# A change to a kernel

A Trainium2 kernel in raw Bass. Each change is traced through the code before it is run; then its result is given, and at the end why.

## The inputs

From the reference program:

~~~python
D_MODEL = 1024
BATCH = 1
SEQ = 1024
DEPTH = 1
DEC_BATCH = 8
DEC_SEQ = 4
PAST_LEN = 256
PAGE_SIZE = 128
MIX_WIDTH = D_MODEL
M_HEADS = 4
M_HEAD_DIM = MIX_WIDTH // 2 // M_HEADS
M_WIDTH = M_HEADS * M_HEAD_DIM
M_CHUNK = 64
A_HEADS = 8
A_HEAD_DIM = (MIX_WIDTH - M_WIDTH) // A_HEADS
A_WIDTH = A_HEADS * A_HEAD_DIM
IDX_HEADS = 8
IDX_DIM = 64
TOPK_MAX = 256
Q_BLOCK = 128
ROPE_THETA = 500000.0
ROT_FRACTION = 4
D_FF = -(-8 * D_MODEL // (3 * 256)) * 256
ALPHA = (2 * DEPTH) ** 0.25
BETA = (8 * DEPTH) ** -0.25
LN_EPS = 1e-5
IN_SPLITS = (M_WIDTH, M_WIDTH, M_WIDTH, M_WIDTH, M_HEADS, M_HEADS,
             A_WIDTH, A_WIDTH, A_WIDTH,
             IDX_HEADS * IDX_DIM, IDX_DIM, IDX_HEADS)
IN_DIM = sum(IN_SPLITS)
kernel_name = "hymba_mlstm_dsa_deepnorm_step"
_drawn_inputs = setup_inputs
def setup_inputs(seed: int = 0) -> dict:
    key = jax.random.key(seed)
    ks = jax.random.split(key, 24)
    n_pages = PAST_LEN // PAGE_SIZE
    n_used = DEC_BATCH * n_pages
    n_pool = n_used + n_used // 4
    nrm = lambda k, shape, scale: jax.random.normal(k, shape, jnp.float32) * scale
    f_bias = jnp.linspace(3.0, 6.0, M_HEADS, dtype=jnp.float32)
    b_gate = jnp.concatenate([nrm(ks[10], (DEPTH, M_HEADS), 0.1),
                              f_bias[None, :] + nrm(ks[11], (DEPTH, M_HEADS), 0.1)], axis=-1)
    return {
        "x_prompt": nrm(ks[0], (BATCH, SEQ, D_MODEL), 1.0),
        "x_sample": nrm(ks[1], (DEC_BATCH, DEC_SEQ, D_MODEL), 1.0),
        "cache_k": nrm(ks[2], (DEPTH, n_pool, PAGE_SIZE, A_HEADS, A_HEAD_DIM), 1.0),
        "cache_v": nrm(ks[3], (DEPTH, n_pool, PAGE_SIZE, A_HEADS, A_HEAD_DIM), 1.0),
        "cache_kidx": nrm(ks[4], (DEPTH, n_pool, PAGE_SIZE, IDX_DIM), 1.0),
        "state_C": nrm(ks[5], (DEPTH, DEC_BATCH, M_HEADS, M_HEAD_DIM, M_HEAD_DIM), 0.1),
        "state_n": nrm(ks[6], (DEPTH, DEC_BATCH, M_HEADS, M_HEAD_DIM), 0.1),
        "state_m": nrm(ks[7], (DEPTH, DEC_BATCH, M_HEADS), 1.0),
        "page_table": jax.random.permutation(ks[8], n_pool)[:n_used].reshape(DEC_BATCH, n_pages).astype(jnp.int32),
        "w_in": nrm(ks[9], (DEPTH, D_MODEL, IN_DIM), D_MODEL ** -0.5),
        "b_gate": b_gate,
        "w_out": nrm(ks[12], (DEPTH, MIX_WIDTH, D_MODEL), MIX_WIDTH ** -0.5 * BETA),
        "ln1_g": 1.0 + nrm(ks[13], (DEPTH, D_MODEL), 0.05),
        "ln1_b": nrm(ks[14], (DEPTH, D_MODEL), 0.02),
        "w_gate": nrm(ks[15], (DEPTH, D_MODEL, D_FF), D_MODEL ** -0.5),
        "w_up": nrm(ks[16], (DEPTH, D_MODEL, D_FF), D_MODEL ** -0.5),
        "w_down": nrm(ks[17], (DEPTH, D_FF, D_MODEL), D_FF ** -0.5 * BETA),
        "ln2_g": 1.0 + nrm(ks[18], (DEPTH, D_MODEL), 0.05),
        "ln2_b": nrm(ks[19], (DEPTH, D_MODEL), 0.02),
    }
def setup_inputs(seed=0):
    import zlib
    import numpy as np
    out = dict(_drawn_inputs(seed))
    spreads = {}
    factors = {'ln1_b': 2.748, 'ln2_b': 2.846}
    for name, (base, spread) in spreads.items():
        noise = np.random.default_rng([zlib.crc32(name.encode()), seed]).standard_normal(out[name].shape)
        drawn = base * np.exp(spread * noise) if base else spread * noise
        out[name] = __import__('jax').numpy.asarray(drawn.astype(out[name].dtype))
    for name, factor in factors.items():
        out[name] = (out[name] * factor).astype(out[name].dtype)
    return out
~~~

## The kernel

This version passes the check below. Parts that the changes do not touch are left out, as marked.

~~~python
import concourse.bass as bass
from concourse import mybir
from contextlib import ExitStack
F32 = mybir.dt.float32
F32R = mybir.dt.float32r
I32 = mybir.dt.int32
ALU = mybir.AluOpType
ACT = mybir.ActivationFunctionType
P = 128
D = 1024
KD = D // P
SEQ = 1024
NB, NT = 8, 4
SMP = NB * NT
T = SEQ + SMP
TILES = SEQ // P + 1
LAST = TILES - 1
CH = T // 3
MH = 4
# ... lines 20 to 23 left out
SC_W = PAST + SMP
# ... lines 25 to 40 left out
def rows(i):
    return SMP if i == LAST else P
def build(nc, x_prompt, x_sample, cache_k, cache_v, cache_kidx, state_C, state_n, state_m, page_table,
# ... lines 44 to 49 left out
    with ctx:
        def sem(name):
            return ctx.enter_context(nc.semaphore(name))
        arena_base = -(-nc.sbuf_base // 32) * 32
        ctx.enter_context(nc.sbuf_tensor("arena", [P, ARENA], F32))
        top = [0]
        def put(name, word, n, dt=F32):
            return nc.alloc_sbuf_tensor_at(name, [P, n], dt, offset=arena_base + 4 * word)[:, :]
        def take(n, name="buffer"):
            word = -(-top[0] // 8) * 8
            top[0] = word + n
            assert top[0] <= ARENA, top[0]
            return put(name, word, n)
        sq = take(6 * P).rearrange("p (c n) -> p c n", n=P)
        ident, causal, causal_t, ones = (sq[:, c, :] for c in range(4))
        expand = sq[0:SMP, 4:6, :]
        rope = take(TILES * 32).rearrange("p (i c n) -> p i c n", c=2, n=16)
        small = take(64 + SMP * 2)
        wsel_mask = small[:, 0:64].rearrange("p (g n) -> p g n", g=2)
        new_mask, new_mask_t = small[0:SMP, 64:96], small[0:SMP, 96:128]
        crow = take(T + MH * P)
        not_first = crow[0:MH, 0:T]
        head_row = crow[0:MH, T:T + MH * P].rearrange("q (h n) -> q h n", h=MH)
        iw = take(TILES * AH).rearrange("p (i h) -> p i h", h=AH)
        wcol = take(2)
        wsel = take(2 * SMP).rearrange("p (g n) -> p g n", g=2)
        gate_b = take(2)
        ptab = ctx.enter_context(nc.sbuf_tensor("ptab", [1, NB * PAGES], I32))
        m8 = take(32)
        scd = take(SC_W)
        qbd = take(NB * 4 * SMP).rearrange("p (q b n) -> p q b n", q=4, b=NB)
        gates = take(2 * T).rearrange("p (w t) -> p w t", w=2)
        mixT = take(8 * T, "mixT").rearrange("p (k t) -> p k t", t=T)
        mixT_at = top[0] - 8 * T
        qT = mixT[:, 4:8, :]
        after_mix = top[0]
        kT_flat = take(4 * T, "kT")
        kT_at = top[0] - 4 * T
        kT = kT_flat.rearrange("p (k t) -> p k t", t=T)
        mkT_flat = take(4 * T, "mkT")
        mkT_at = top[0] - 4 * T
        mkT = mkT_flat.rearrange("p (k t) -> p k t", t=T)
        iqT = take(4 * T, "iqT").rearrange("p (k t) -> p k t", t=T)
        iqT_at = top[0] - 4 * T
        moT = iqT
        kiT = take(T, "kiT")
        kiT_at = top[0] - T
        widths = [(i + 1) * P for i in range(TILES - 1)]
        score_flat = take(sum(widths[FIRST_SPARSE:]), "scores")
        score_at = top[0] - sum(widths[FIRST_SPARSE:])
# ... lines 100 to 103 left out
        stage_flat = take(STG * HALF, "stage")
        stage_at = top[0] - STG * HALF
        stage = stage_flat.rearrange("p (s n) -> p s n", s=STG)
        ropet = take(AH // 2 * 32)
        work0 = -(-top[0] // 8) * 8
        top[0] = work0
        PARTS = [(0, 0), (0, 1), (1, 0)]
        XS0 = (ARENA - 2 * KD * T) // 8 * 8
        assert work0 + 16 * KD <= XS0
        xs1 = put("xT_split", XS0, 2 * KD * T, F32R).rearrange("p (s k t) -> p s k t", s=2, k=KD)
        wsplit = [put(f"w_split{u}", at, 2 * KD * HALF, F32R).rearrange("p (s k n) -> p s k n", s=2, k=KD)
                  for u, at in enumerate((mixT_at, mkT_at))]
        wraw = [put(f"w_unit{u}", at, KD * HALF).rearrange("p (k n) -> p k n", k=KD)
                for u, at in enumerate((kT_at + 2048, iqT_at))]
        wsm = put("w_small", kT_at, KD * 80).rearrange("p (k n) -> p k n", k=KD)
        wsm_s = put("w_small_split", kT_at + KD * 80, 2 * KD * NSM, F32R).rearrange("p (s k n) -> p s k n", s=2, k=KD)
        wgate_s = put("w_gates_split", work0, 2 * KD * 8, F32R).rearrange("p (s k n) -> p s k n", s=2, k=KD)
        fstage = put("feature_stage", iqT_at + 2048, FST * CH).rearrange("p (s n) -> p s n", s=FST)
        xin = score_flat[:, 0:3 * D].rearrange("p (s n) -> p s n", s=3)
        kix = put("index_pages", mixT_at + 4 * T, 2048).rearrange("p (j n) -> p j n", n=P)
        kix_flat = kix.rearrange("p j n -> p (j n)")
        kixT = put("index_pages_turned", mixT_at + 4 * T + 2048, 2048).rearrange("p (j n) -> p j n", n=P)
        relu = kT_flat[:, 0:4 * 512].rearrange("p (s n) -> p s n", s=4)
        relud = relu[:, 0:2, 0:SC_W]
        top[0] = work0
        v_tm = take(TILES * AW).rearrange("p (i n) -> p i n", n=AW)
        mv_tm = take(TILES * 512).rearrange("p (i n) -> p i n", n=512)
        work1 = top[0]
        PS = [ctx.enter_context(nc.psum_tensor(f"bank{i}", [P, 512], F32)) for i in range(8)]
# ... lines 133 to 192 left out
        def tile_cols(i):
            return slice(i * P, i * P + rows(i))
        n_sparse = LAST - FIRST_SPARSE
        top[0] = work1
        masked = take(2 * SEQ).rearrange("p (s n) -> p s n", s=2)
        probT = take(2 * SEQ).rearrange("p (s j n) -> p s j n", s=2, j=LAST)
        att_out = take(2 * AW).rearrange("p (s n) -> p s n", s=2)
        kraw_at = top[0]
        kraw = take(2 * PAGES * AW).rearrange("p (s j n) -> p s j n", s=2, j=PAGES)
        prob_s = take(SC_W)
        probT_s = take(3 * P).rearrange("p (j n) -> p j n", n=P)
        negmax = take(4)
        rowsum = take(2 * AH).rearrange("p (s h) -> p s h", s=2)
        rinv = take(2 * AH).rearrange("p (s h) -> p s h", s=2)
# ... lines 207 to 209 left out
        kT_new = put("kT_new", stage_at + 1568, 4 * SMP).rearrange("p (q n) -> p q n", q=4)
# ... lines 211 to 303 left out
        def dve_attention(dve):
# ... lines 305 to 309 left out
            dve.tensor_copy(kT_new, kT[:, :, SEQ:T]).then_inc(dense_ready, 1)
            dve.wait_ge(dense_ready, 4)
            dve.wait_ge(masks_done, n_sparse + 1)
            for what, n in schedule:
                if what == "scores":
# ... lines 315 to 327 left out
                    if nc_ == 2:
                        dve.scalar_tensor_tensor(out=m8[:, 2:3], in0=m8[:, 0:1], scalar=1.0, in1=m8[:, 1:2],
                                                 op0=ALU.mult, op1=ALU.max).then_inc(neg_step, 1)
# ... lines 331 to 333 left out
                    dve.tensor_scalar(negmax[:, n % 2:n % 2 + 1], m8[:, 2:3], -(AD ** -0.5), None, ALU.mult)\
# ... lines 335 to 343 left out
                if 1 <= n <= N2 and steps2[n - 1][1] == AH - 1:
                    o = order[steps2[n - 1][0]]
                    dve.wait_ge(att_values, n)
                    dve.reciprocal(rinv[:, o % 2, :], rowsum[:, o % 2, :]).then_inc(dense_ready, 1)
# ... lines 348 to 350 left out
                    dve.tensor_tensor(att_out[:, o % 2, :].rearrange("p (h n) -> p h n", h=AH),
                                      PS[6][:, :].rearrange("p (h n) -> p h n", h=AH),
                                      rinv[:, o % 2, :].unsqueeze(2).to_broadcast([P, AH, AD]), ALU.mult)\
                        .then_inc(att_scaled, 1)
        def act_attention(act):
            for what, n in schedule:
# ... lines 357 to 366 left out
                if n < N2:
# ... lines 368 to 372 left out
                    act.activation(probT[:, n % 2, 0:k, :],
                                   PS[4][:, 0:k * P].rearrange("p (j n) -> p j n", n=P), ACT.Copy).then_inc(att_left, 1)
                if n >= 2 and steps2[n - 2][1] == AH - 1:
                    i = steps2[n - 2][0]
                    act.wait_ge(att_oT, order[i] + 1)
                    act.activation(qT[:, :, tile_cols(i)], PS[7][:, :].rearrange("p (k n) -> p k n", k=4), ACT.Copy)\
                        .then_inc(att_put, 1)
        def sp_attention(sp):
# ... lines 381 to 390 left out
            for n, dst in enumerate((mkT, mixT[:, 0:4, :], moT)):
# ... lines 392 to 420 left out
        def pe_samples(pe):
# ... lines 422 to 425 left out
            for g in range(2):
                S = PS[4 + g]
                pe.wait_ge(masks_done, n_sparse + 1)
                pe.matmul(S[:, 0:SC_W], expand[:, g, :], scd[0:SMP, :], start=True, stop=False, skip_group_check=True)
# ... lines 430 to 453 left out
                pe.transpose(PS[2][0:SMP, PAGES * P:3 * P], prob_s[:, PAST:SC_W], ident).then_inc(smp_turned, 1)
                pe.wait_ge(smp_put, g + 1)
                pe.wait_ge(vpage_in[g], 16 * PAGES * 4)
                for b4 in range(4):
                    for q in range(4):
                        o = PS[6 + g][:, (4 * b4 + q) * SMP:(4 * b4 + q + 1) * SMP]
                        cols, hp = slice(32 * b4, 32 * b4 + 32), slice(q * P, (q + 1) * P)
                        for j in range(PAGES):
                            pe.matmul(o, vpage[g][:, b4, j, hp], probT_s[:, j, cols], start=(j == 0), stop=False)
                        mm = pe.matmul(o, v_tm[0:SMP, LAST, hp], probT_s[0:SMP, 2, cols], start=False, stop=True)
                    mm.then_inc(smp_values, 1)
        def act_samples(act):
            act.wait_ge(att_turned, turned_before[N2])
            for g in range(2):
                for b4 in range(4):
                    b = 4 * g + b4
                    for j in range(PAGES):
# ... lines 471 to 473 left out
                        act.activation(kpT[:, b % 2, :, j * P:(j + 1) * P],
                                       PS[(PAGES * b + j) % 2][:, :].rearrange("p (q n) -> p q n", q=4), ACT.Copy)\
# ... lines 476 to 482 left out
                act.activation(probT_s[:, 0:2, :], PS[2][:, 0:2 * P].rearrange("p (j n) -> p j n", j=2), ACT.Copy)
                act.activation(probT_s[0:SMP, 2, :], PS[2][0:SMP, 2 * P:3 * P], ACT.Copy).then_inc(smp_put, 1)
        def dve_samples(dve):
            for g in range(2):
# ... lines 487 to 491 left out
                dve.tensor_scalar(negmax[:, 2:3], m8[:, 0:1], -(AD ** -0.5), None, ALU.mult).then_inc(smp_mask, 1)
                dve.wait_ge(smp_exp, g + 1)
                dve.reciprocal(m8[:, 1:2], negmax[:, 3:4]).then_inc(smp_step, 1)
                dve.wait_ge(smp_step, 3 * g + 2)
                dve.tensor_scalar(prob_s, prob_s, m8[:, 1:2], None, ALU.mult).then_inc(smp_norm, 1)
                dve.wait_ge(smp_values, 4 * (g + 1))
                for h in range(AH):
                    lo = 64 * (h % 2)
                    src = PS[6 + g][lo:lo + 64, :].rearrange("p (b q n) -> p b q n", b=4, q=4)
                    c = dve.tensor_copy(qT[lo:lo + 64, h // 2, SEQ + 16 * g:SEQ + 16 * g + 16]
                                        .rearrange("p (b t) -> p b t", b=4), src[:, :, h // 2, NT * h:NT * h + NT])
                c.then_inc(smp_step, 1)
            dve.wait_ge(smp_step, 6)
        CK = TILES
# ... lines 506 to 513 stand in the diff
        st = put("weighted_scores", kT_at + 3 * T, T)
        c_smp = put("c_sample", score_at, 2 * NB * P).rearrange("p (s b n) -> p s b n", s=2, b=NB)
        kw = put("mk_weighted", score_at + 2048, LAST * P).rearrange("p (c n) -> p c n", c=LAST)
        kw_smp = put("mk_weighted_sample", score_at + 3072, NB * P).rearrange("p (b n) -> p b n", b=NB)
        top[0] = work0 + 3 * T
        acol = take(CK * MH, "a_columns").rearrange("p (c h) -> p c h", h=MH)
        qn = take(SMP, "q_times_n")
        n_all = take(NB * MH + MH, "n_columns")
        n_rows = take(P, "n_rows_in")
        n_out = take(P, "n_rows_out")
        assert top[0] <= work0 + LAST * AW
        a_row, g_row = gates[0:MH, 0, :], gates[0:MH, 1, :]
        lf, ig = g_row, a_row
        b_row = put("b_row", kiT_at, T)[0:MH, :]
        m_row = put("m_row", stage_at + 512, T)[0:MH, :]
        m_prev = put("m_before", stage_at + 1696 + 16, LAST + NB)
        log_one = put("log_one", stage_at + 1736, 1)
        m_in, nst_in = sem("m_in"), sem("nst_in")
        c_in = [sem(f"c_in{s}") for s in range(2)]
        row_step, row_act = sem("row_step"), sem("row_act")
        mp_zero = sem("mp_zero")
        a_turned, a_put = sem("a_turned"), sem("a_put")
        bc_filled, bc_freed = sem("bc_filled"), sem("bc_freed")
        wt_arg, wt_exp, qg_done, qn_done = sem("wt_arg"), sem("wt_exp"), sem("qg_done"), sem("qn_done")
# ... lines 538 to 543 stand in the diff
        ROWS_DONE = 3 + NB + 3
        def sp_rows(sp):
            sp.wait_ge(row_step, 3 + NB)
            sp.dma_start(m_prompt[0, 0, :].rearrange("(h n) -> h n", n=1), m_row[:, SEQ - 1:SEQ]).then_inc(m_stored, 16)
            sp.dma_start(m_sample[0].rearrange("b h -> h b"),
                         m_row[:, SEQ:T].rearrange("h (b t) -> h b t", b=NB)[:, :, NT - 1],
                         allow_slow_non_contiguous=True).then_inc(m_stored, 16)
        def sp_mlstm(sp):
            sp.wait_ge(smp_values, 4)
            def load_c(h):
                sp.dma_start(c_smp[:, h % 2, :, :], state_C[0, :, h].rearrange("b d e -> d b e"))\
# ... lines 555 to 558 left out
            for h in range(MH):
                sp.wait_ge(cs_done, 6 * h + 4)
                sp.dma_start(C_prompt[0, 0, h], state[:, LAST - 1, 0:P]).then_inc(cp_stored, 16)
# ... lines 562 to 568 left out
            sp.dma_start(n_sample[0].rearrange("b h d -> (b h) d"), n_out[0:NB * MH, :]).then_inc(n_stored, 16)
            sp.dma_start(n_prompt[0, 0], n_out[NB * MH:NB * MH + MH, :]).then_inc(n_stored, 16)
        def sp_mlstm_end(sp):
            sp.wait_ge(n_stored, 32)
            sp.wait_ge(m_stored, 32)
            sp.wait_ge(cp_stored, 16 * MH)
            for s in range(2):
                sp.wait_ge(c_stored[s], 32)
        def dve_rows(dve):
# ... lines 578 to 582 left out
            dve.scalar_tensor_tensor(out=b_row, in0=lf, scalar=-1.0, in1=lf, op0=ALU.mult, op1=ALU.max)\
# ... lines 584 to 588 left out
            dve.tensor_tensor_scan(b_row, not_first, lf, 0.0, ALU.mult, ALU.add)
            dve.tensor_tensor_scan(m_row[:, 0:SEQ], lf[:, 0:SEQ], ig[:, 0:SEQ], 0.0, ALU.add, ALU.max)\
                .then_inc(row_step, 1)
            dve.wait_ge(m_in, 16)
            for b in range(NB):
                c = slice(SEQ + NT * b, SEQ + NT * b + NT)
# ... lines 595 to 598 left out
            dve.tensor_copy(m_prev[0:MH, 1:LAST],
                            m_row[:, 0:SEQ].rearrange("h (c t) -> h c t", t=P)[:, 0:LAST - 1, P - 1])
# ... lines 601 to 604 left out
            dve.tensor_tensor(g_row[:, 0:SEQ].rearrange("h (c t) -> h c t", t=P),
                              b_row[:, 0:SEQ].rearrange("h (c t) -> h c t", t=P),
                              m_prev[0:MH, 0:LAST].unsqueeze(2).to_broadcast([MH, LAST, P]), ALU.add)
            dve.tensor_tensor(g_row[:, SEQ:T].rearrange("h (c t) -> h c t", t=NT),
                              b_row[:, SEQ:T].rearrange("h (c t) -> h c t", t=NT),
# ... lines 610 to 616 left out
        def act_columns(act):
            act.wait_ge(a_turned, 1)
            act.activation(acol[:, 0:LAST, :], PS[3][:, 0:LAST * MH].rearrange("p (c h) -> p c h", h=MH), ACT.Copy)
            act.activation(acol[0:SMP, LAST, :], PS[3][0:SMP, LAST * MH:CK * MH], ACT.Copy)
            act.activation(n_all[:, 0:NB * MH], PS[3][:, 64:64 + NB * MH], ACT.Copy).then_inc(a_put, 1)
# ... lines 622 to 633 left out
        def pe_mlstm(pe):
# ... lines 635 to 641 left out
            def scores(h, s):
# ... lines 643 to 646 left out
                for i, c in enumerate(range(4 * s, min(4 * s + 4, CK))):
                    r = rows(c)
                    pe.matmul(PS[2][0:r, i * P:i * P + r], mkT[:, h, tile_cols(c)], mixT[:, h, tile_cols(c)],
# ... lines 650 to 652 left out
            def updates(h, s):
                pe.wait_ge(kw_done, 3 * h + s + 1)
                hs_ = slice(h * P, (h + 1) * P)
                for i in range(2):
# ... lines 657 to 664 left out
                            mm = pe.matmul(bank[:, (2 * e + 1) * P:(2 * e + 2) * P], kw[:, c, :], ones, start=True, stop=True)
                    else:
                        for b in range(4):
                            mm = pe.matmul(bank[:, b * P:(b + 1) * P], kw_smp[0:SMP, 4 * i + b, :], mv_tm[0:SMP, LAST, hs_],
                                           start=True, stop=True)
                    mm.then_inc(u_ps, 1)
            def outputs(h, s):
                w = 3 * h + s
                hs_ = slice(h * P, (h + 1) * P)
                num, den = PS[6], PS[7]
# ... lines 675 to 681 stand in the diff
                              skip_group_check=True)
                    for i in range(4):
                        c = 4 * s + i
                        o, q = slice(i * P, (i + 1) * P), qg[:, h % 2, tile_cols(c)]
                        pe.matmul(num[:, o], mv_tm[:, c, hs_], st[:, tile_cols(c)], start=True, stop=(c == 0),
                                  skip_group_check=True)
                        if c:
                            pe.matmul(num[:, o], state[:, c - 1, 0:P], q, start=False, stop=True, skip_group_check=True)
                            mm = pe.matmul(den[:, o], state[:, c - 1, P:2 * P], q, start=False, stop=(i == 3),
                                           skip_group_check=True)
                else:
# ... lines 693 to 695 left out
                    pe.matmul(num[:, 0:SMP], mv_tm[0:SMP, LAST, hs_], st[0:SMP, SEQ:T], start=True, stop=False,
                              skip_group_check=True)
                    for b in range(NB):
                        c = SEQ + NT * b
                        pe.matmul(num[:, NT * b:NT * b + NT], c_smp[:, h % 2, b, :], qg[:, h % 2, c:c + NT],
                                  start=False, stop=True, skip_group_check=True)
                    pe.matmul(den[:, 0:SMP], ones[0:SMP, :], st[0:SMP, SEQ:T], start=True, stop=False)
                    pe.matmul(den[:, 0:SMP], ones, qn, start=False, stop=True)
                    for b in range(NB):
                        mm = pe.matmul(den[:, P + b:P + b + 1], kw_smp[0:SMP, b, :], ones[0:SMP, 0:1], start=True, stop=True)
                mm.then_inc(nd_ps, 1)
# ... lines 707 to 732 left out
        def act_mlstm(act):
            def spread(h, part):
                if h >= 2 and part == 0:
                    act.wait_ge(h_done, 3 * (h - 1))
                    act.wait_ge(cs_done, 6 * (h - 1))
                    act.wait_ge(qg_done, h - 1)
                for c in range(3):
                    n = 9 * h + 3 * part + c
                    act.wait_ge(bc_filled, n + 1)
                    act.activation(sets[h % 2][part][:, c * CH:(c + 1) * CH], PS[n % 2][:, 0:CH],
                                   (ACT.Copy, ACT.Exp, ACT.Exp)[part], scale=(1.0, 1.0, -1.0)[part]).then_inc(bc_freed, 1)
            def weights(h):
                wt = sets[h % 2][0]
# ... lines 746 to 751 left out
            def keys(h, s):
                wt, w = sets[h % 2][0], 3 * h + s
                act.wait_ge(st_ps, w + 1)
                if h:
                    act.wait_ge(u_ps, 6 * (h - 1) + 2 * s + 2)
                    act.wait_ge(nd_ps, 3 * h)
                if s < 2:
                    for i in range(4):
                        c = 4 * s + i
                        e = act.activation(kw[:, c, :], PS[3][:, i * P:(i + 1) * P], ACT.Copy,
                                           scale=wt[:, (c + 1) * P - 1:(c + 1) * P])
                else:
                    for b in range(NB):
# ... lines 765 to 770 stand in the diff
            weights(0)
            for h in range(MH):
                for s in range(3):
# ... lines 774 to 791 stand in the diff
                else:
                    pool.wait_ge(nd_ps, 3 * h)
                pool.tensor_tensor(qn.rearrange("p (b t) -> p b t", b=NB),
# ... lines 795 to 803 stand in the diff
        def dve_mlstm(dve):
            def argument(h):
                wt = sets[h % 2][0]
                dve.wait_ge(bc_freed, 9 * h + 3)
                dve.tensor_tensor(wt[:, 0:SEQ].rearrange("p (c t) -> p c t", t=P),
                                  wt[:, 0:SEQ].rearrange("p (c t) -> p c t", t=P),
                                  causal_t.unsqueeze(1).to_broadcast([P, LAST, P]), ALU.add)
                dve.tensor_tensor(wt[0:SMP, SEQ:T], wt[0:SMP, SEQ:T], new_mask_t, ALU.add).then_inc(wt_arg, 1)
            def weigh(h, s):
                w = 3 * h + s
                dve.wait_ge(st_ps, w + 1)
                dve.wait_ge(wt_exp, h + 1)
                if w >= 3:
                    dve.wait_ge(nd_ps, w - 2)
                r, cols = (P, slice(4 * s * P, (4 * s + 4) * P)) if s < 2 else (SMP, slice(SEQ, T))
                dve.tensor_tensor(st[0:r, cols], PS[2][0:r, 0:cols.stop - cols.start], sets[h % 2][0][0:r, cols], ALU.mult)\
                    .then_inc(st_done, 1)
            def carry(h, s):
                gb = sets[h % 2][1]
                for i in range(2):
# ... lines 824 to 826 left out
                    if s < 2:
                        for e in range(2):
                            c = 4 * s + 2 * i + e
                            if c == 0:
                                if h:
                                    dve.wait_ge(nd_ps, 3 * h)
                                    dve.wait_ge(cp_stored, 16 * h)
                                u = dve.tensor_copy(state[:, 0, :], bank[:, 0:2 * P])
                            else:
                                dve.wait_ge(cs_step, LAST * h + c)
                                u = dve.scalar_tensor_tensor(
                                    out=state[:, c, :], in0=state[:, c - 1, :], scalar=gb[:, (c + 1) * P - 1:(c + 1) * P],
                                    in1=bank[:, 2 * e * P:(2 * e + 2) * P], op0=ALU.mult, op1=ALU.add)
                            u.then_inc(cs_step, 1)
                        dve.wait_ge(cs_step, LAST * h + 4 * s + 2 * i + 2)
                        u = dve.tensor_copy(n_all[:, NB * MH + h:NB * MH + h + 1], state[:, c, P:P + 1])
                    else:
                        for b in range(4):
                            t = SEQ + NT * (4 * i + b) + NT - 1
                            x = c_smp[:, h % 2, 4 * i + b, :]
# ... lines 847 to 867 stand in the diff
                    dve.wait_ge(qn_done, h + 1)
# ... lines 869 to 888 stand in the diff
        gs = put("gate_up_split", GS0, 8 * KD * P, F32R).rearrange("p (u s w k n) -> p u s w k n", u=2, s=2, w=2, k=KD)
        ws = put("weight_split", WS0, 4 * KD * P, F32R)
        hs = put("hidden_split", HS0, 4 * 2 * T, F32R).rearrange("p (m s t) -> p m s t", m=4, s=2)
        y_acc = put("y_acc", 768, KD * T).rearrange("p (k t) -> p k t", t=T)
        graw = put("gate_up", 9216, 2 * KD * P).rearrange("p (w k n) -> p w k n", w=2, k=KD)
        silu = put("silu", 11264, 2 * CH).rearrange("p (s n) -> p s n", s=2)
        hidden = put("hidden", 11968, CH)
        stats = put("stats", 12320, TILES * 48).rearrange("p (i n) -> p i n", n=48)
        moments = put("moments", 12752, TILES * 2).rearrange("p (i n) -> p i n", n=2)
        rstd = put("rstd", 12776, TILES)
        gain_col, bias_col = put("gain_columns", 12792, KD), put("bias_columns", 12800, KD)
        x_tm = put("x_tm", GS0 + 4 * KD * P, TILES * D).rearrange("p (i n) -> p i n", n=D)
        y_tm = put("y_tm", GS0, TILES * D).rearrange("p (i n) -> p i n", n=D)
        wdraw = put("down_weight", WD0, 2 * D).rearrange("p (k n) -> p k n", k=2)
        os_ = put("out_weight_split", HS0, 4 * KD * P, F32R).rearrange("p (u s k n) -> p u s k n", u=2, s=2, k=KD)
        oraw = put("out_weight", HS0 + 4096, 2 * KD * P).rearrange("p (s k n) -> p s k n", s=2, k=KD)
        o_y = put("out_y", HS0 + 6144, 2 * T).rearrange("p (s t) -> p s t", s=2)
        gain, bias_ = (put(f"norm_{n}", HS0 + 4 * T + r * D, D) for r, n in enumerate(("gain", "bias")))
# ... lines 907 to 912 left out
        mix_hi, mix_lo = sem("mix_hi"), sem("mix_lo")
# ... lines 914 to 917 left out
        gu_ps, silu_done, h_made, h_step, h_hi2, h_lo2 = (sem(s) for s in (
# ... lines 919 to 936 left out
        def sp_x_back(sp):
            sp.wait_ge(mix_lo, KD)
# ... lines 939 to 944 left out
        def pe_out(pe):
            pe.sem_inc(y_ps, 6)
            pe.sem_inc(turned, 6)
            def product(j, u, first=False):
                pe.wait_ge(o_lo, j * 2 + (2 + u + 1))
                for c in range(3):
                    pe.wait_ge(y_put, j * 6 + (3 * u + c + 1))
                    for k in range(KD):
                        if first and c == 0:
                            pe.wait_ge(mix_lo, k + 1)
                        for a, b in PARTS:
                            mm = pe.matmul(PS[3 * u + c][:, 0:CH], os_[:, u, a, k, :], xs[:, b, k, c * CH:(c + 1) * CH],
                                           start=(k == 0 and (a, b) == PARTS[0]),
                                           stop=(k == KD - 1 and (a, b) == PARTS[-1]))
# ... lines 959 to 976 left out
        def act_out(act):
            act.sem_inc(y_put, 6)
            def high(j, u):
                act.wait_ge(o_in[u], j * 16 + 16)
                act.wait_ge(y_ps, j * 6 + (3 * u + 3))
                act.activation(os_[:, u, 0], oraw[:, u], ACT.Copy).then_inc(o_hi, 1)
            def empty(j, u):
                for c in range(3):
                    act.wait_ge(y_ps, j * 6 + (6 + 3 * u + c + 1))
                    if c == 0:
# ... lines 987 to 994 stand in the diff
                empty(j, 0)
                high(j + 1, 0)
                empty(j, 1)
            high(MD // 2 - 1, 1)
            empty(MD // 2 - 1, 0)
            empty(MD // 2 - 1, 1)
        def dve_out(dve):
            dve.sem_inc(added, 2)
            dve.sem_inc(o_lo, 2)
            def low(j, u):
                dve.wait_ge(o_hi, j * 2 + (u + 1))
                dve.tensor_tensor(os_[:, u, 1], oraw[:, u], os_[:, u, 0].bitcast(F32), ALU.subtract).then_inc(o_lo, 1)
            def add(j, u):
                for g in range(3):
# ... lines 1009 to 1012 left out
                        y = bank[:, :].rearrange("p (i n) -> p i n", i=4)
                    else:
                        x = x_tm[0:SMP, LAST, bass.ds(j * (2 * P) + u * P, P)]
                        y = bank[0:SMP, 0:P]
                    dve.scalar_tensor_tensor(out=x, in0=x, scalar=float(ALPHA), in1=y, op0=ALU.mult, op1=ALU.add)\
                        .then_inc(added, 1)
            def stat(j, u):
                for g in range(3):
                    dve.wait_ge(added, j * 6 + (2 + 3 * u + g + 1))
                    for i in range(4 * g, min(4 * g + 4, TILES)):
# ... lines 1023 to 1030 stand in the diff
            low(0, 1)
            dve.wait_ge(x_back, 16 * TILES)
            with dve.Fori(0, MD // 2 - 1) as j:
                add(j, 0)
                low(j + 1, 0)
                stat(j, 0)
                add(j, 1)
                low(j + 1, 1)
                stat(j, 1)
            add(MD // 2 - 1, 0)
# ... lines 1041 to 1044 left out
        def dve_x1(dve):
# ... lines 1046 to 1056 left out
            dve.reciprocal(rstd, rstd).then_inc(nm["stat"], 1)
            dve.wait_ge(nm["stat"], 3)
            for i in range(TILES + 2):
                if i < TILES:
                    r = rows(i)
                    x = x_tm[0:r, i, :]
                    dve.tensor_scalar(x, x, moments[0:r, i, 0:1], rstd[0:r, i:i + 1], ALU.subtract, ALU.mult)\
# ... lines 1064 to 1128 left out
        def pe_ffn(pe):
            def gate(g, u, first=False):
                pe.wait_ge(g_lo, g * 2 + (u + 2))
                for c in range(3):
# ... lines 1133 to 1139 left out
                    for w in range(2):
                        for k in range(KD):
                            for a, b in PARTS:
                                mm = pe.matmul(PS[2 * c + w][:, 0:CH], gs[:, u, a, w, k, :],
                                               xs[:, b, k, c * CH:(c + 1) * CH],
                                               start=(k == 0 and (a, b) == PARTS[0]),
                                               stop=(k == KD - 1 and (a, b) == PARTS[-1]))
# ... lines 1147 to 1166 left out
        def high(act, g, u):
            act.wait_ge(g_in, g * 64 + (32 * u + 32))
            act.wait_ge(gu_ps, g * 6 + (3 * u + 3))
            act.activation(gs[:, u, 0], graw, ACT.Copy).then_inc(g_hi, 1)
        def act_ffn(act):
# ... lines 1172 to 1177 left out
            def high_down(g):
                act.wait_ge(wd_in, g * 16 + 16)
                act.wait_ge(d_ps, g * (3 * MD) + 3 * MD)
                act.activation(wds[:, 0], wdraw, ACT.Copy).then_inc(wd_hi, 1)
            def body(g, last=False):
                high(act, g, 1)
                gates_(g, 0)
                if not last:
                    high(act, g + 1, 0)
# ... lines 1187 to 1191 left out
        def dve_ffn(dve):
            def hide(g, u, s):
                for c in range(3):
                    n = 3 * u + c
                    slot, cols = 2 * s + u, slice(c * CH, (c + 1) * CH)
# ... lines 1197 to 1199 left out
                    dve.tensor_tensor(hidden, silu[:, n % 2, :], PS[2 * c + 1][:, 0:CH], ALU.mult).then_inc(h_made, 1)
                    dve.wait_ge(h_made, g * 6 + (3 + n + 1))
                    dve.tensor_copy(hs[:, slot, 0, cols], hidden).then_inc(h_hi2, 1)
                    dve.wait_ge(h_hi2, g * 6 + (n + 1))
                    dve.tensor_tensor(hs[:, slot, 1, cols], hidden, hs[:, slot, 0, cols].bitcast(F32), ALU.subtract)\
# ... lines 1205 to 1215 left out
            dve.tensor_scalar(y_acc, y_acc, float(ALPHA), None, ALU.mult).then_inc(x1_scaled, 1)
# ... lines 1217 to 1223 left out
        def pool_ffn(pool):
            def low(g, u):
                pool.wait_ge(g_hi, g * 2 + (u + 1))
                pool.tensor_tensor(gs[:, u, 1], graw, gs[:, u, 0].bitcast(F32), ALU.subtract).then_inc(g_lo, 1)
# ... lines 1228 to 1232 left out
            low(0, 0)
            with pool.Fori(0, GROUPS - 1) as g:
                low(g, 1)
                low(g + 1, 0)
                low_down(g)
            low(GROUPS - 1, 1)
# ... lines 1239 to 1261 left out
        def act_y(act):
# ... lines 1263 to 1269 left out
            for c in range(3):
                for n in range(2 * BATCHES[c].start, 2 * BATCHES[c].stop):
                    i, g = divmod(n, 2)
                    act.wait_ge(nm["nT"], n + 1)
                    act.activation(y_tm[0:rows(i), i, 512 * g:512 * g + 512], PS[n % 4][0:rows(i), :], ACT.Copy)\
                        .then_inc(nm["nput"], 1)
                act.wait_ge(nm["var_in"], c + 1)
                t = slice(BATCHES[c].start, BATCHES[c].stop)
                act.activation(rstd[:, t], rstd[:, t], ACT.Sqrt).then_inc(nm["std"], 1)
                centre(BATCHES[c])
        def dve_y(dve):
# ... lines 1281 to 1283 left out
            def stat(c):
# ... lines 1285 to 1299 left out
                t = slice(BATCHES[c].start, BATCHES[c].stop)
                dve.tensor_scalar(rstd[:, t], moments[:, t, 1], float(EPS), None, ALU.add).then_inc(nm["var_in"], 1)
                dve.wait_ge(nm["std"], c + 1)
                dve.reciprocal(rstd[:, t], rstd[:, t]).then_inc(nm["stat"], 1)
                step += 1
                dve.wait_ge(nm["stat"], step)
                for i in BATCHES[c]:
                    dve.scalar_tensor_tensor(out=moments[:, i, 0:1], in0=moments[:, i, 0:1], scalar=-1.0,
                                             in1=rstd[:, i:i + 1], op0=ALU.mult, op1=ALU.mult).then_inc(nm["shift"], 1)
            def scale(c):
                dve.wait_ge(nm["gb_in"], 32)
                for i in BATCHES[c]:
                    y = y_tm[0:rows(i), i, :]
                    dve.wait_ge(nm["centred"], i + 1)
                    dve.tensor_tensor(y, y, gain[0:rows(i), :], ALU.mult).then_inc(nm["gained"], 1)
# ... lines 1315 to 1348 left out
        def act_phase5(act):
            act_out(act)
            high(act, 0, 0)
# ... lines 1352 to 1398 left out
        def _(sp):
# ... lines 1400 to 1461 left out
            sp.dma_start(iw_dram, iw[0:SMP, LAST, :]).then_inc(wcol_in, 16)
# ... lines 1463 to 1486 left out
        def _(pe):
            pe.wait_ge(square_in, 16)
            for n, job in enumerate(jobs):
# ... lines 1490 to 1503 left out
                elif kind == "tm":
# ... lines 1505 to 1508 left out
                    else:
# ... lines 1510 to 1512 left out
                        for k in range(KD):
                            for a, b in PARTS:
                                mm = pe.matmul(bank[0:rows(i), 0:HALF], xs1[:, a, k, tile_cols(i)], w[:, b, k, :],
                                               start=(k == 0 and (a, b) == PARTS[0]),
                                               stop=(k == KD - 1 and (a, b) == PARTS[-1]))
                elif kind == "ikf":
                    _, c = job
                    pe.wait_ge(wsm_lo, 2)
                    for k in range(KD):
                        for a, b in PARTS:
                            mm = pe.matmul(bank[0:NSM, 0:CH], wsm_s[:, a, k, :], xs1[:, b, k, c * CH:(c + 1) * CH],
                                           start=(k == 0 and (a, b) == PARTS[0]),
                                           stop=(k == KD - 1 and (a, b) == PARTS[-1]))
# ... lines 1526 to 1546 left out
                elif kind == "idxd":
                    _, g = job
                    pe.wait_ge(freed, pos["kxT", 3] + 1)
                    for b4 in range(4):
# ... lines 1551 to 1556 left out
                        for q in range(4):
                            mm = pe.matmul(o[:, PAST:SC_W], qbd[:, q, b, :], kiT[:, SEQ:T],
                                           start=(q == 0), stop=(q == 3), tile_position=(0, 32 * b4))
                elif kind == "scd":
                    pe.wait_ge(freed, pos["idxd", 1] + 1)
                    pe.wait_ge(wsel_done, 2)
                    for g in range(2):
                        mm = pe.matmul(bank[0:SMP, 0:SC_W], wsel[:, g, :], relud[:, g, :], start=(g == 0), stop=(g == 1))
                elif kind == "fm":
# ... lines 1566 to 1568 left out
                    for k in range(KD):
                        for a, b in PARTS:
                            mm = pe.matmul(bank[:, 0:CH], wsplit[n_unit % 2][:, a, k, (m % 2) * P:(m % 2 + 1) * P],
                                           xs1[:, b, k, c * CH:(c + 1) * CH],
                                           start=(k == 0 and (a, b) == PARTS[0]),
                                           stop=(k == KD - 1 and (a, b) == PARTS[-1]))
                elif kind == "gate":
                    _, w, c = job
                    for k in range(KD):
                        for a, b in PARTS:
                            mm = pe.matmul(bank[0:MH, 0:CH], wgate_s[:, a, k, 4 * w:4 * w + 4],
                                           xs1[:, b, k, c * CH:(c + 1) * CH],
                                           start=(k == 0 and (a, b) == PARTS[0]),
                                           stop=(k == KD - 1 and (a, b) == PARTS[-1]))
# ... lines 1583 to 1585 left out
        def _(act):
            def high(n):
                act.wait_ge(w_in_s, 16 * (n + 1))
                if n >= 2:
                    act.wait_ge(filled, unit_end[n - 2] + 1)
                act.activation(wsplit[n % 2][:, 0], wraw[n >= 4], ACT.Copy).then_inc(w_hi, 1)
# ... lines 1592 to 1594 left out
            for n, job in enumerate(jobs):
                for unit in high_before.get(n, ()):
                    high(unit)
                    if unit == 1:
                        act.wait_ge(wsm_in, 32)
                        act.activation(wsm_s[:, 0], wsm[:, :, 0:NSM], ACT.Copy).then_inc(wsm_hi, 1)
                        act.activation(wgate_s[:, 0], wsm[:, :, NSM:80], ACT.Copy).then_inc(wsm_hi, 1)
# ... lines 1602 to 1615 left out
                if kind == "xT":
                    _, i, j = job
                    out = act.activation(xs1[:, 0, 4 * j:4 * j + 4, tile_cols(i)],
                                         bank[:, :].rearrange("p (k n) -> p k n", k=4)[:, :, 0:rows(i)], ACT.Copy)
                elif kind == "tm":
                    _, g, u, i = job
                    r, st = rows(i), stage[:, stage_no[job] % STG, :]
                    if g == "ik":
                        act.activation(iw[0:r, i, :], bank[0:r, IDX_D:NSM], ACT.Copy,
                                       scale=float(AH ** -0.5 * IDX_D ** -0.5))
                        act.activation(st[0:r, IDX_D:2 * IDX_D], bank[0:r, 0:IDX_D], ACT.Copy)
                        out = act.activation(st[0:r, 0:IDX_D], bank[0:r, 0:IDX_D], ACT.Copy)
                    else:
                        out = act.activation(st[0:r, :], bank[0:r, 0:HALF], ACT.Copy)
                elif kind == "ikf":
                    _, c = job
                    out = act.activation(kiT[0:NSM, c * CH:(c + 1) * CH], bank[0:NSM, 0:CH], ACT.Copy)
                elif kind == "tr":
                    _, g, u, i = job
                    r = rows(i)
                    if g == "ik":
                        out = act.activation(kiT[:, tile_cols(i)], bank[:, 0:r], ACT.Copy)
# ... lines 1638 to 1682 left out
        def _(pool):
# ... lines 1684 to 1686 left out
            def rope_tile(job):
# ... lines 1688 to 1699 left out
                pool.tensor_tensor(t[:, :, 24:32], s[:, :, 0:8], sin[:, :, 8:16], ALU.mult).then_inc(rope_step, 1)
# ... lines 1701 to 1703 left out
            def low(n):
                pool.wait_ge(w_hi, n + 1)
                hi, lo = wsplit[n % 2][:, 0], wsplit[n % 2][:, 1]
                pool.tensor_tensor(lo, wraw[n >= 4], hi.bitcast(F32), ALU.subtract).then_inc(w_lo, 1)
# ... lines 1708 to 1725 left out
        def _(dve):
# ... lines 1727 to 1734 left out
            for job in idx_jobs:
# ... lines 1736 to 1738 left out
                cols = slice(512 * c, 512 * c + wd)
# ... lines 1740 to 1742 left out
                if h == 0:
                    dve.tensor_scalar(score[i][:, cols], src, w, None, ALU.mult).then_inc(scored, 1)
                else:
                    dve.wait_ge(scored, idx_no["idx", i, h - 1, c] + 1)
                    dve.scalar_tensor_tensor(out=score[i][:, cols], in0=src, scalar=w, in1=score[i][:, cols],
                                             op0=ALU.mult, op1=ALU.add).then_inc(scored, 1)
# ... lines 1749 to 1776 left out
            for i in range(FIRST_SPARSE, TILES - 1):
                dve.tensor_scalar(score[i], score[i], -2e38, NEG, ALU.is_gt, ALU.mult).then_inc(masks_done, 1)
# ... lines 1779 to 1787 left out
            dve.tensor_scalar(sd, sd, -2e38, NEG, ALU.is_gt, ALU.mult).then_inc(masks_done, 1)
# ... lines 1789 to 1845 left out
~~~

## The check

Each version is built for the chip and then run in the instruction-level simulator with its race detector on. The run must end, and the outputs must be finite and agree with the reference within bounds. A version can fail by a data race, a semaphore race, a deadlock, NaN or inf, wrong values, a read of memory that it has not written, or a refusal by the build. The simulator fills memory that was never written with NaN and refuses most reads of bytes that still belong to an earlier tile. The race detector takes semaphore waits and drains, with what follows from them, as order. Queue order serves between TensorE's matmuls and transposes, except in the row-tile case below; on another engine it does not order a compute instruction's write after an earlier compute instruction's read, whatever the distance. It also counts as data races, when nothing orders them, two engines on one PSUM bank and 32-partition quadrant, reads included; two matmuls from different row tiles of one tiling mode into one bank and quadrant; and two Pool instructions in which different Q7 cores both read or both write the same 16 partitions, the cores being counted from each operand's start partition. A wait on an engine's compute instruction covers its earlier compute instructions. Most reads of SBUF or PSUM bytes last written under another tensor's name are refused, padding included.

## Change 1, to the kernel above

~~~diff
--- before.py
+++ after.py
@@ -506,8 +506,8 @@
         top[0] = work1
         qg = take(2 * T, "mq_scaled").rearrange("p (s t) -> p s t", s=2)
         state = take(LAST * 2 * P, "state").rearrange("p (c n) -> p c n", c=LAST)
-        hden = take(4 * P, "denominator")
-        assert top[0] <= kraw_at
+        hden = take(2 * 4 * P, "denominator").rearrange("p (s n) -> p s n", s=2)
+        hnum = take(2 * 4 * P, "numerator").rearrange("p (s n) -> p s n", s=2)
         sets = []
         for word in (kT_at, work0):
             sets.append([put(f"spread_{word}_{r}", word + r * T, T) for r in range(3)])
@@ -538,6 +538,7 @@
         st_ps, st_done, kw_done = sem("st_ps"), sem("st_done"), sem("kw_done")
         nd_ps, u_ps, cs_done, h_done = sem("nd_ps"), sem("u_ps"), sem("cs_done"), sem("h_done")
         cs_step, h_step, gated = sem("cs_step"), sem("h_step"), sem("gated")
+        den_taken, num_taken, inverted = sem("den_taken"), sem("num_taken"), sem("inverted")
         c_stored = [sem(f"c_stored{s}") for s in range(2)]
         cp_stored, m_stored = sem("cp_stored"), sem("m_stored")
         n_final, n_back, n_out_put, n_stored = sem("n_final"), sem("n_back"), sem("n_out_put"), sem("n_stored")
@@ -675,7 +676,8 @@
                 pe.wait_ge(st_done, w + 1)
                 pe.wait_ge(qg_done, h + 1)
                 if w:
-                    pe.wait_ge(h_done, w)
+                    pe.wait_ge(den_taken, w)
+                    pe.wait_ge(num_taken, w)
                 if s < 2:
                     pe.wait_ge(cs_done, 6 * h + 2 * s + 2)
                     pe.matmul(den[:, 0:4 * P], ones, st[:, 4 * s * P:(4 * s + 4) * P], start=True, stop=False,
@@ -765,6 +767,13 @@
                         t = SEQ + NT * b + NT - 1
                         e = act.activation(kw_smp[0:SMP, b, :], PS[3][0:SMP, 0:P], ACT.Copy, scale=wt[0:SMP, t:t + 1])
                 e.then_inc(kw_done, 1)
+            def take_num(h, s):
+                w = 3 * h + s
+                act.wait_ge(nd_ps, w + 1)
+                if w >= 2:
+                    act.wait_ge(h_done, w - 1)
+                n = 4 * P if s < 2 else SMP
+                act.activation(hnum[:, w % 2, 0:n], PS[6][:, 0:n], ACT.Copy).then_inc(num_taken, 1)
             act.wait_ge(smp_values, NB)
             for part in range(3):
                 spread(0, part)
@@ -774,18 +783,21 @@
                     keys(h, s)
                     if h + 1 < MH:
                         spread(h + 1, s)
+                    if s:
+                        take_num(h, s - 1)
                 if h + 1 < MH:
                     weights(h + 1)
+                take_num(h, 2)
             act.wait_ge(n_back, 1)
             act.activation(n_out[0:NB * MH + MH, :], PS[0][0:NB * MH + MH, 0:P], ACT.Copy).then_inc(n_out_put, 1)
         def pool_mlstm(pool):
             pool.wait_ge(fm_loaded, 16 * 3)
-            for h in range(MH):
-                gb = sets[h % 2][1]
+            def scale_queries(h):
                 pool.wait_ge(bc_freed, 9 * h + 6)
                 if h >= 2:
                     pool.wait_ge(nd_ps, 3 * (h - 1))
-                pool.tensor_tensor(qg[:, h % 2, :], mixT[:, h, :], gb, ALU.mult).then_inc(qg_done, 1)
+                pool.tensor_tensor(qg[:, h % 2, :], mixT[:, h, :], sets[h % 2][1], ALU.mult).then_inc(qg_done, 1)
+            def queries_by_n(h):
                 pool.wait_ge(qg_done, h + 1)
                 if h == 0:
                     pool.wait_ge(a_put, 1)
@@ -795,9 +807,25 @@
                                    qg[:, h % 2, SEQ:T].rearrange("p (b t) -> p b t", b=NB),
                                    n_all[:, h:NB * MH:MH].unsqueeze(2).to_broadcast([P, NB, NT]), ALU.mult)\
                     .then_inc(qn_done, 1)
-                if h:
-                    gate_out(pool, h - 1)
-            gate_out(pool, MH - 1)
+            def divide(h, s):
+                w = 3 * h + s
+                n, cols = (4 * P, slice(4 * s * P, (4 * s + 4) * P)) if s < 2 else (SMP, slice(SEQ, T))
+                pool.wait_ge(inverted, w + 1)
+                pool.wait_ge(num_taken, w + 1)
+                pool.wait_ge(qg_done, h + 1)
+                pool.tensor_tensor(mixT[:, h, cols], hnum[:, w % 2, 0:n], hden[:, w % 2, 0:n], ALU.mult)\
+                    .then_inc(h_done, 1)
+            scale_queries(0)
+            queries_by_n(0)
+            for h in range(MH):
+                divide(h, 0)
+                if h + 1 < MH:
+                    scale_queries(h + 1)
+                divide(h, 1)
+                divide(h, 2)
+                if h + 1 < MH:
+                    queries_by_n(h + 1)
+                gate_out(pool, h)
         def gate_out(pool, h):
             pool.wait_ge(h_done, 3 * (h + 1))
             pool.tensor_tensor(mixT[:, h, :], mixT[:, h, :], moT[:, h, :], ALU.mult).then_inc(gated, 1)
@@ -847,21 +875,17 @@
                             u = dve.scalar_tensor_tensor(out=x, in0=x, scalar=gb[:, t:t + 1],
                                                          in1=bank[:, b * P:(b + 1) * P], op0=ALU.mult, op1=ALU.add)
                     u.then_inc(cs_done, 1)
-            def divide(h, s):
+            def denominator(h, s):
                 w = 3 * h + s
                 em = sets[h % 2][2]
                 n, cols = (4 * P, slice(4 * s * P, (4 * s + 4) * P)) if s < 2 else (SMP, slice(SEQ, T))
                 dve.wait_ge(nd_ps, w + 1)
                 dve.wait_ge(bc_freed, 9 * h + 9)
-                if w:
-                    dve.wait_ge(h_done, w)
-                dve.scalar_tensor_tensor(out=hden[:, 0:n], in0=PS[7][:, 0:n], scalar=-1.0, in1=em[:, cols],
+                if w >= 2:
+                    dve.wait_ge(h_done, w - 1)
+                den = hden[:, w % 2, 0:n]
+                dve.scalar_tensor_tensor(out=den, in0=PS[7][:, 0:n], scalar=-1.0, in1=em[:, cols],
                                          op0=ALU.mult, op1=ALU.max).then_inc(h_step, 1)
-                dve.wait_ge(h_step, 3 * w + 1)
-                dve.tensor_tensor(hden[:, 0:n], PS[7][:, 0:n], hden[:, 0:n], ALU.max).then_inc(h_step, 1)
-                dve.wait_ge(h_step, 3 * w + 2)
-                dve.reciprocal(hden[:, 0:n], hden[:, 0:n]).then_inc(h_step, 1)
-                dve.wait_ge(h_step, 3 * w + 3)
                 if s == 2:
                     n_h = n_all[:, h:NB * MH:MH]
                     g_last = sets[h % 2][1][:, SEQ:T].rearrange("p (b t) -> p b t", b=NB)[:, :, NT - 1]
@@ -869,20 +893,22 @@
                     dve.tensor_tensor(n_h, n_h, g_last, ALU.mult).then_inc(n_final, 1)
                     dve.wait_ge(n_final, 2 * h + 1)
                     dve.tensor_tensor(n_h, n_h, PS[7][:, P:P + NB], ALU.add).then_inc(n_final, 1)
-                dve.wait_ge(qg_done, h + 1)
-                dve.tensor_tensor(mixT[:, h, cols], PS[6][:, 0:n], hden[:, 0:n], ALU.mult).then_inc(h_done, 1)
+                dve.wait_ge(h_step, w + 1)
+                dve.tensor_tensor(den, PS[7][:, 0:n], den, ALU.max).then_inc(den_taken, 1)
+                dve.wait_ge(den_taken, w + 1)
+                dve.reciprocal(den, den).then_inc(inverted, 1)
             argument(0)
             for h in range(MH):
                 weigh(h, 0)
                 weigh(h, 1)
                 carry(h, 0)
-                divide(h, 0)
+                denominator(h, 0)
                 weigh(h, 2)
                 carry(h, 1)
-                divide(h, 1)
+                denominator(h, 1)
                 if h + 1 < MH:
                     argument(h + 1)
-                divide(h, 2)
+                denominator(h, 2)
                 carry(h, 2)
         GS0, WD0, WS0, HS0 = 12808, 21000, 23048, 27144
         xs = put("x_split", XS0, 2 * KD * T, F32R).rearrange("p (s k t) -> p s k t", s=2, k=KD)
@@ -987,8 +1013,9 @@
                         act.wait_ge(turned, j * 6 + (3 * u + 3))
                     act.activation(o_y[:, u, c * CH:(c + 1) * CH], PS[3 * u + c][:, 0:CH], ACT.Copy).then_inc(y_put, 1)
             act.wait_ge(gated, MH)
-            high(0, 0)
             for k in range(KD):
+                if k == KD - 2:
+                    high(0, 0)
                 act.activation(xs[:, 0, k, :], mixT[:, k, :], ACT.Copy).then_inc(mix_hi, 1)
             with act.Fori(0, MD // 2 - 1) as j:
                 high(j, 1)
@@ -1023,8 +1050,9 @@
                         s = dve.bn_stats(stats[0:rows(i), i, bass.ds(j * 12 + 6 * u, 6)],
                                          x_tm[0:rows(i), i, bass.ds(j * (2 * P) + u * P, P)])
                 s.then_inc(col_stat, 1)
-            low(0, 0)
             for k in range(KD):
+                if k == KD - 2:
+                    low(0, 0)
                 dve.wait_ge(mix_hi, k + 1)
                 dve.tensor_tensor(xs[:, 1, k, :], mixT[:, k, :], xs[:, 0, k, :].bitcast(F32), ALU.subtract)\
                     .then_inc(mix_lo, 1)
~~~

### Trace

1. The hunks in order.
   - Layout: `hden` grows to two slots of 512 words, `hnum` (also two slots) is new, and `assert top[0] <= kraw_at` goes.
   - Semaphores `den_taken`, `num_taken`, `inverted` are added.
   - PE `outputs`: the wait on `h_done` becomes waits on `den_taken` and `num_taken`.
   - ACT: `take_num` copies PS[6] into `hnum`, delayed by one step.
   - Pool: `scale_queries`, `queries_by_n`, and a new `divide` that writes `mixT`.
   - DVE: `denominator` replaces `divide`; `h_step` now counts one per w.
   - ACT `act_out`: `high(0, 0)` moves from before the k loop to k == KD - 2 = 6.
   - DVE `dve_out`: `low(0, 0)` moves to k == 6 likewise.

2. Layout in words from `work1`. `qg` takes 2112, `state` 2112 to 4160, `hden` 4160 to 5184, `hnum` 5184 to 6208. `masked` 2048, `probT` 2048 and `att_out` 1024 put `kraw_at` at 5120, and `kraw` is 2048 words with PAGES = 2. So `hden` slot 1 and `hnum` overlap `kraw`. Does anybody still use it? Its consumers come before the last sample matmuls. ACT starts after `act.wait_ge(smp_values, NB)` and DVE samples waited for 8, and PE matmuls complete in order. `prob_s` starts at 7168, beyond 6208. The overlap closes. Each `hnum` and `hden` read covers exactly the 0:n written under the same name.

3. PSUM banks 6 and 7. For w = 1 PE waits `den_taken` 1 and `num_taken` 1. DVE's last PS[7] read at w is the `ALU.max` that increments `den_taken`; at s = 2 the `n_h` add from `PS[7][:, P:P + NB]` stands earlier and is covered. ACT's `take_num` is the only PS[6] read. Pool reads only SBUF in `divide`, which is legal, since GpSimd has no PSUM port.

4. Slot reuse. w = 2 writes slot 0 after `h_done` 1, the Pool read of w = 0. w = 11 writes slot 1 after `h_done` 10, the read of w = 9. Inside DVE, `h_step` w + 1 orders the max and `den_taken` w + 1 orders the reciprocal. Pool waits on `inverted` and `num_taken`. All are single-producer counts.

5. `mixT` and the spread sets. Pool `divide(h, s)` overwrites the columns that `scale_queries(h)` read; `pool.wait_ge(qg_done, h + 1)` orders that. PE's score reads precede the `nd_ps` that the chain includes. `spread(h, 0)` for h = 2 waits `h_done` 3; Pool's third divide follows `inverted` 3, so DVE's reads of `em` and `g_last` for head 0 are done.

6. Is there a cycle? For h = 0, ACT does keys 0, spread(1,0), keys 1, spread(1,1), `take_num(0,0)`, keys 2, spread(1,2), `take_num(0,1)`, weights(1), `take_num(0,2)`. PE `outputs(0,1)` needs `num_taken` 1, given before keys 2. For h = 1, spread(2,0) needs `h_done` 3, and `take_num(0,2)` was issued in the head before. Pool `scale_queries(2)` needs `bc_freed` 24, given by spread(2,1), which precedes `take_num(1,0)`. For h = 3, no spread is left and `take_num(3,2)` needs `h_done` 10, Pool's first divide of that head. The printed waits close no cycle. PE's order of fills against outputs is in lines 707 to 732, left out, and it decides whether spread(h+1,1) can run before `outputs(h,1)`; no finding rests on it.

7. `act_out`. Formerly, after `act.wait_ge(gated, MH)`, ACT ran `high(0, 0)`, whose first line is `act.wait_ge(o_in[u], j * 16 + 16)`. Every `xs` write stood behind the first out-weight load. Now k = 0 to 5 write `xs[:, 0, k, :]` with only `gated` in front. What lies in those bytes?
   - `xs` starts at `XS0`, with 1056 words per k, and `assert work0 + 16 * KD <= XS0` gives XS0 >= work0 + 128.
   - From `work0 + 3 * T` = work0 + 3168: `acol` 36, `qn` at 3208, `n_all` at 3240, `n_rows` at 3280, `n_out` at 3408 to 3536.
   - Relative to XS0 the end of `n_out` is at most 3408, which is within k <= 3. Its start is above XS0: the buffers before `work0` already sum to about 34,700 words, so `n_out` starts near 38,100, while usable SBUF of about 208 KiB (53,248 words) keeps XS0 = ARENA - 16896 at or below 36,352. So `n_out` lies wholly in the part written before k = 6.

8. Who still reads `n_out`? SP: `sp.dma_start(n_sample..., n_out[0:NB * MH, :]).then_inc(n_stored, 16)` and the `n_prompt` store. They follow ACT's `n_out_put`, and their completion is awaited only in `sp_mlstm_end`: `sp.wait_ge(n_stored, 32)`. Does `gated` 4 imply it? Pool's last `gate_out` follows `h_done` 12, from `inverted` and `num_taken`; no SP store of `n_out` is in that chain. ACT's own n_out activation comes before the stores and says nothing of their end. The Trainium skill's DMA page says only the full completion count shows that a DMA is done. So the DMA reads and the ACT write to `xs[:, 0, k <= 3]` have no printed order left.

9. The DVE side. `state[:, LAST - 1, 0:P]` is at work1 + 3904 = work0 + 13120. The low half starts at XS0 + 8448, so that address is at most XS0 + 12992, 4544 into the half and in k <= 4. SP stores it for h = 3 with `cp_stored`, whose 64 is awaited only in `sp_mlstm_end`; `carry(3, 0)` waits for 48. Formerly `low(0, 0)` waited `o_hi` 1, hence `o_in`, before any low write. Now `xs[:, 1, 4, :]` needs only `mix_hi` 5, hence `gated`. This is a second access of the same kind.

10. Could another line order these? SP's calls between `sp_mlstm_end` and the first `o_in` load, and anything between `act_mlstm` and `act_phase5`, are left out. In the printed lines, `o_in` was the only link from SP's progress past `sp_mlstm_end` to ACT's and DVE's `xs` writes.

11. The moved pair itself: ACT issues `high(0, 0)` after `mix_hi` 6, DVE's `low(0, 0)` stands after `mix_lo` 6, and PE's `product` waits `o_lo` 3, two of which come from `sem_inc`. No cycle. `y_ps` 3 comes from `pe.sem_inc(y_ps, 6)`.

12. Weighing. The double-buffered division is consistent in the printed lines. The hoisted splits lose the wait that stood between the final stores of `n_out` and `state` and their overwriting. A detector that follows semaphore order reports this whatever the timing, unless an unseen wait covers it. The expected failure is a data race between SP's stores and the `xs` writes, the `n_out` one probably first; a deadlock from PE's unseen fill order ranks well behind.

Verdict before the run: it fails with a data race (chance of passing: 24 in 100).

### Result

The version failed with a data race.

~~~text
RaceCondition: Single-core race (core 0)
WRITE(x_split_115) without proper synchronization with prior op WRITE(n_rows_out_110) which is Activation instruction #676, but this WRITE is only synchronized with Activation instructions through #675.
Prior Instruction I-11909 : ACT Activation wait:S[n_back]>=1 out=[dt.float32@n_rows_out_110_set:[[128, 36], [1, 128]]] in=[dt.float32@bank0_set:[[512, 36], [1, 128]], 0, 1, 0] func=ActivationFunctionType.Copy  update:S[n_out_put]++1
Current Instruction I-11914 : ACT Activation out=[dt.float32r@x_split_115_set+2112:[[16896, 128], [1, 1056]]] in=[dt.float32@mixT_61_set+2112:[[8448, 128], [1, 1056]], 0, 1, 0] func=ActivationFunctionType.Copy  update:S[mix_hi]++1
~~~

## Trying a fix

Step 8's missing order is the fault: the message pairs the k = 2 write (`x_split_115` +2112, I-11914) with ACT's `n_rows_out_110` write, #676. Waiting for `n_stored` 32 covers both that write and its readers. `cp_stored` 64 cures step 9's twin; `cs_done` 24 covers final `updates` and `carry`.

~~~diff
--- before.py
+++ after.py
@@ -1014,4 +1014,7 @@
                     act.activation(o_y[:, u, c * CH:(c + 1) * CH], PS[3 * u + c][:, 0:CH], ACT.Copy).then_inc(y_put, 1)
             act.wait_ge(gated, MH)
+            act.wait_ge(cs_done, 6 * MH)
+            act.wait_ge(n_stored, 32)
+            act.wait_ge(cp_stored, 16 * MH)
             for k in range(KD):
                 if k == KD - 2:
~~~

All three waits precede the first `xs` write, and DVE inherits them through `mix_hi`. `cs_done` 24 also covers late reads of `gb` and `mv_tm`, which `gated` need not cover. The counts are the printed totals, and the awaited stores need nothing from `act_out`, so no deadlock is expected. A hidden race in the division or an unseen access in the `xs` bytes remains the main risk. Chance of passing: 81 in 100.

The patched version passed the check.

The pass confirms the patch as a whole. It was not run on a chip. It cures the fault with more order than needed: the bytes of step 9 lie only in the low half, so `cp_stored` could be awaited in `dve_out`, and no run tested `cs_done` alone. ACT's first six splits now also wait for the stores of `n_out` and `C_prompt`, though `n_out` lies under only part of them. That `n_stored` covers ACT's write, and `cs_done` the `updates`, rests partly on left-out lines.

## Why change 1 failed

The deciding rule comes from the message: ACT queue order does not order two ACT writes to the same bytes in this check, so a wait or an explicit drain has to. The check's own text states the like for a write after an earlier read.

Before the change `act.wait_ge(o_in[u], ...)` likely brought that order back through SP, whose stores follow `n_out` and are awaited in `sp_mlstm_end`. With `gated` alone, the chain reaches back to `take_num(3, 2)`, issued just before `n_out` is written.

For the named pair the Trainium skill calls ACT's queue strict FIFO, and whether a chip would disturb those two writes was not tested. SP's reads of `n_out` and `state` lost the same wait in the printed lines, so a chip could store wrong bytes (not run).

The trace in hindsight. Steps 7 and 8 decided it: `n_out` lies under the first `xs` slices, and moving `high(0, 0)` took the `o_in` wait away. Recounted, `n_out` spans work0 + 3408 to 3536 and starts at most at XS0 + 3280, ending at most at XS0 + 3408, which agrees with the reported slice.

Step 12 is false in "a data race between SP's stores and the `xs` writes, the `n_out` one probably first": the reported prior access is ACT's own write of `n_out`. Step 8 set that write aside without testing it against `xs`.

The `state` access of step 9 is ordered in the patched version by the `cp_stored` wait, though no message named it. Its pass also settles the doubts of steps 2 and 6 for this check. Steps 2, 6 and 10 touched left-out lines, and the 34,700 words of step 7 could not be formed fully from print.

To carry over. When a wait-bearing call is moved behind writes to a reused region, list every earlier access to those bytes, the same engine's own writes and DMA stores included, and find which remaining wait covers each.
